# A change to a kernel

A Trainium2 kernel in raw Bass. Each change is traced through the code before it is run; then its result is given, and at the end why.

## The inputs

From the reference program:

~~~python
D_MODEL = 1024
BATCH = 1
SEQ = 512
DEPTH = 1
DEC_BATCH = 8
DEC_SEQ = 8
PAST_LEN = 4096
PAGE_SIZE = 128
D_MIX = D_MODEL
D_A = D_MIX // 2
D_B = D_MIX - D_A
DH_A = 128
H_A = D_A // DH_A
DH_B = 64
H_B = D_B // DH_B
CONV_W = 4
CHUNK = 64
R_DECAY = 64
R_AAA = 64
R_GATE = 128
D_A_IN = 4 * D_A + 2 * H_A
D_B_IN = 3 * D_B + R_DECAY + R_AAA + R_GATE
D_IN = D_A_IN + D_B_IN
N_EXPERTS = 16
N_GROUPS = 4
EXPERTS_PER_GROUP = N_EXPERTS // N_GROUPS
TOP_K = 2
D_EXP = 512
ALPHA = (2 * DEPTH) ** 0.25
BETA = (8 * DEPTH) ** -0.25
LN_EPS = 1e-5
GN_EPS_A = 1e-6
GN_EPS_B = 64e-5
kernel_name = 'hybrid_mlstm_rwkv7_moe_step'
_drawn_inputs = setup_inputs
def setup_inputs(seed: int = 0) -> dict:
    key = jax.random.key(seed)
    ks = iter(jax.random.split(key, 48))
    f32 = jnp.float32
    nrm = lambda shape, s=1.0: jax.random.normal(next(ks), shape, f32) * s
    return {
        'x_prompt': nrm((BATCH, SEQ, D_MODEL)),
        'x_sample': nrm((DEC_BATCH, DEC_SEQ, D_MODEL)),
        'state_mlstm_C': nrm((DEPTH, DEC_BATCH, H_A, DH_A, DH_A), 0.1),
        'state_mlstm_n': nrm((DEPTH, DEC_BATCH, H_A, DH_A), 0.1),
        'state_mlstm_m': nrm((DEPTH, DEC_BATCH, H_A)),
        'state_mlstm_conv': nrm((DEPTH, DEC_BATCH, CONV_W - 1, 2 * D_A)),
        'state_rwkv_S': nrm((DEPTH, DEC_BATCH, H_B, DH_B, DH_B), 0.1),
        'state_rwkv_shift': nrm((DEPTH, DEC_BATCH, D_B_IN)),
        'ln0_g': 1.0 + nrm((D_MODEL,), 0.02),
        'ln0_b': nrm((D_MODEL,), 0.02),
        'w_in': nrm((DEPTH, D_MODEL, D_IN), D_MODEL ** -0.5),
        'conv_w': nrm((DEPTH, CONV_W, 2 * D_A), CONV_W ** -0.5),
        'conv_b': nrm((DEPTH, 2 * D_A), 0.02),
        'b_i': nrm((DEPTH, H_A), 0.1),
        'b_f': 3.0 + nrm((DEPTH, H_A), 0.5),
        'gn_a_g': 1.0 + nrm((DEPTH, D_A), 0.02),
        'mu_shift': jax.random.uniform(next(ks), (DEPTH, D_B_IN), f32),
        'w0': jax.random.uniform(next(ks), (DEPTH, D_B), f32, minval=-4.0, maxval=0.0),
        'w2': nrm((DEPTH, R_DECAY, D_B), 0.5 * R_DECAY ** -0.5),
        'a0': nrm((DEPTH, D_B), 0.1),
        'a2': nrm((DEPTH, R_AAA, D_B), 0.5 * R_AAA ** -0.5),
        'g2': nrm((DEPTH, R_GATE, D_B), R_GATE ** -0.5),
        'k_k': 1.0 + nrm((DEPTH, D_B), 0.1),
        'k_a': 1.0 + nrm((DEPTH, D_B), 0.1),
        'r_k': nrm((DEPTH, H_B, DH_B), 0.1),
        'lnx_g': 1.0 + nrm((DEPTH, D_B), 0.02),
        'lnx_b': nrm((DEPTH, D_B), 0.02),
        'w_out': nrm((DEPTH, D_MIX, D_MODEL), BETA * D_MIX ** -0.5),
        'ln1_g': 1.0 + nrm((DEPTH, D_MODEL), 0.02),
        'ln1_b': nrm((DEPTH, D_MODEL), 0.02),
        'w_router': nrm((D_MODEL, N_EXPERTS), D_MODEL ** -0.5),
        'b_router': nrm((N_EXPERTS,), 0.01),
        'we_gate': nrm((DEPTH, N_EXPERTS, D_MODEL, D_EXP), D_MODEL ** -0.5),
        'we_up': nrm((DEPTH, N_EXPERTS, D_MODEL, D_EXP), D_MODEL ** -0.5),
        'we_down': nrm((DEPTH, N_EXPERTS, D_EXP, D_MODEL), BETA * D_EXP ** -0.5),
        'ln2_g': 1.0 + nrm((DEPTH, D_MODEL), 0.02),
        'ln2_b': nrm((DEPTH, D_MODEL), 0.02),
    }
def setup_inputs(seed=0):
    import zlib
    import numpy as np
    out = dict(_drawn_inputs(seed))
    spreads = {}
    factors = {'gn_a_g': 5.922, 'lnx_g': 8.0, 'lnx_b': 16.962, 'ln2_g': 8.645, 'ln2_b': 7.896}
    for name, (base, spread) in spreads.items():
        noise = np.random.default_rng([zlib.crc32(name.encode()), seed]).standard_normal(out[name].shape)
        drawn = base * np.exp(spread * noise) if base else spread * noise
        out[name] = jnp.asarray(drawn.astype(out[name].dtype))
    for name, factor in factors.items():
        out[name] = (out[name] * factor).astype(out[name].dtype)
    return out
~~~

## The kernel

This version passes the check below. Parts that the changes do not touch are left out, as marked.

~~~python
from contextlib import ExitStack
import math
import numpy as np
import concourse.bass as bass
import concourse.mybir as mybir
from concourse.alu_op_type import AluOpType as ALU
F32 = mybir.dt.float32
BF16 = mybir.dt.bfloat16
U32 = mybir.dt.uint32
ACT = mybir.ActivationFunctionType
AX = mybir.AxisListType
D, SEQ, NB, LS = 1024, 512, 8, 8
NS = NB * LS
N = SEQ + NS
TILES = SEQ // 128 + 1
PT = TILES - 1
KD = D // 128
DA, DB = 512, 512
HA, DHA = 4, 128
# ... lines 20 to 30 left out
def rows(i):
    return 128 if i < PT else NS
def cols(i):
    return slice(128 * i, 128 * i + rows(i))
def build(nc, dr, stage=9):
    with ExitStack() as ctx:
        def sem(name):
            return ctx.enter_context(nc.semaphore(name))
        arena = ctx.enter_context(nc.sbuf_tensor("arena", [128, 53200], F32))
        banks = ctx.enter_context(nc.psum_tensor("banks", [128, 4096], F32))
        bank = [banks[:, 512 * i:512 * i + 512] for i in range(8)]
        HALF = N // 2
        PAIR0 = 512 - HALF
        def pair(n):
            at = 1024 * (n % 2) + PAIR0
# ... lines 46 to 61 left out
        keep = Region(0, KEEP)
        ident = keep(128)
# ... lines 64 to 70 left out
        sel = keep(HA, 128)
        headsel = keep(2)
        seqmask = keep(NB)
        NPRM = 74
        prmc = keep(NPRM)
# ... lines 76 to 79 left out
        gn_a, lnx_g, lnx_b = keep(DA), keep(DB), keep(DB)
        hg = keep(TILES, D)
# ... lines 82 to 88 left out
        S = keep(NJ, 128)
# ... lines 90 to 95 left out
        woldb = keep(HA, 12)
        colg = keep(3, TILES, HA)
# ... lines 98 to 102 left out
        outs = keep(5, 128)
        mv = keep(TILES, 2)
        st6 = keep(2, 6)
        rstd = keep(TILES)
        ssum, sqs = keep(HB), keep(HB)
        diag = keep(6)
        prow = keep(128)
        ln_g = arena[:, arr_off(arr):arr_off(arr) + D]
        ln_b = arena[:, arr_off(arr) + D:arr_off(arr) + 2 * D]
        x = hg
        ln_rows, ln_cols = outs[0:16, 0, :], outs[:, 1, 0:16]
        t1 = Region(KEEP, T1)
        raw = [t1(604) for _ in range(2)]
        t1_after_raw = t1.at
# ... lines 117 to 121 left out
        shrows, cvrows, nrows = g(14, 128), g(8, 128), g(128)
        g = Region(t1_after_raw + N + DB + 585 + 14 * 128, T1)
        LI, LF, bb, mm, d0, d1, wsr, emt, ta_, tb_ = (g(N) for _ in range(10))
        m0r, mprev, blast, mlast, wold = g(8), g(12), g(12), g(12), g(12)
        gbias, gw = keep(2), g(KD, 64)
        assert g.at <= KEEP + T1
# ... lines 128 to 139 left out
        xwm = c.at
# ... lines 141 to 158 left out
        xT = t2(KD, N)
# ... lines 160 to 188 left out
        ones, before = (keep(64).bitcast(BF16) for _ in range(2))
# ... lines 190 to 204 left out
        for at in (KEEP + T1, arr_off(arr)):
# ... lines 206 to 220 left out
        q_ = Sems()
# ... lines 222 to 230 left out
        def wcol(n):
# ... lines 232 to 234 left out
            if n < 22 and what in (MV, MO):
                return (2 + what // MO) * DA + 128 * j
            if n < 22:
                return DA_IN + DB * (R_, K_, V_).index(what) + 128 * j
            return DA * ((n - 22) % 2) + 128 * ((n - 22) // 2)
# ... lines 240 to 252 left out
        def Q(c):
            return slice(32 * c, 32 * c + 32)
        LOW, HIGH = slice(0, 64), slice(64, 128)
        PAIRS = ((0, Q(0), Q(1)), (1, Q(2), Q(3)))
        def hooks(i, l):
            return ("Z", "U", "O", "G")[l] if i else None
        MU, CWR, CBR, KKR, KAR, W0R, A0R, RKR = 0, 14, 46, 54, 58, 62, 66, 70
# ... lines 260 to 265 left out
        def sa(ap):
            return ap[:, SEQ:N].rearrange("p (b t) -> p b t", b=NB)
        def wide(ap, n):
# ... lines 269 to 274 stand in the diff
                if i == 0:
                    for v, name in ((0, "ln0_g"), (1, "ln0_b")):
                        sp.dma_start(ln_rows[8 * v:8 * v + 8], flat(dr[name], KD)).then_inc(x_loaded[1], 16)
            for n in range(SLOTS):
                if n >= NW:
# ... lines 280 to 285 stand in the diff
                        sp.dma_start(dr["x_kept"][128 * i:128 * i + rows(i), :], x[0:rows(i), i, :]).then_inc(q_["x_kept"], 16)
                if n == 1:
                    for ap, name in ((ln_g, "ln0_g"), (ln_b, "ln0_b")):
# ... lines 289 to 292 left out
                    for ap, name, w in ((gn_a, "gn_a_g", DA), (lnx_g, "lnx_g", DB), (lnx_b, "lnx_b", DB)):
                        sp.dma_start(ap, brow(dr[name][0], w)).then_inc(q_["gn_loaded"], 16)
            stored = 0
            def store(dst, src, **kw):
                nonlocal stored
                stored += 1
                sp.dma_start(dst, src, **kw).then_inc(q_["stored"], 16)
# ... lines 300 to 308 left out
            store(dr["p_m"][0].rearrange("b h -> h b"), mrow[0:HA, 3:4], allow_slow_non_contiguous=True)
            store(dr["s_m"][0].rearrange("b h -> h b"), mrow[0:HA, 4:12], allow_slow_non_contiguous=True)
# ... lines 311 to 321 left out
            for h in range(HB):
                sp.wait_ge(q_["ss_read"], h + 1)
                store(dr["s_S"][0, :, h].rearrange("b v k -> v b k"), Sld[64 * (h % 2):64 * (h % 2) + 64, h // 2, :, :])
                if h == HB - 1:
                    sp.wait_ge(q_["ss_projected"], HB)
                    sp.wait_ge(q_["x_kept"], 16 * TILES)
                    for i in range(TILES):
                        sp.dma_start(xln[0:rows(i), i, :], dr["x_kept"][128 * i:128 * i + rows(i), :]).then_inc(q_["x_back"], 16)
            sp.wait_ge(q_["stored"], 16 * stored)
            sp.wait_ge(q_["hb_done"], TILES)
            for ap, src, w in ((l1g, dr["ln1_g"][0], D), (l1b, dr["ln1_b"][0], D), (l2g, dr["ln2_g"][0], D), (l2b, dr["ln2_b"][0], D), (brr, dr["b_router"], NE)):
                sp.dma_start(ap, brow(src, w)).then_inc(q_["x_back"], 16)
# ... lines 334 to 338 left out
            def expert_w(e_, p_):
                wgu, wd = wexp[p_]
                for g_, name in enumerate(("we_gate", "we_up")):
                    sp.dma_start(wgu[:, g_], dr[name][0, bass.ds(e_, 1)].rearrange("a (p k) c -> p (a k) c", k=KD)).then_inc(wgu_loaded[p_], 16)
# ... lines 343 to 375 left out
        def _(pool):
            step = [0]
            def link(ins):
                step[0] += 1
                ins.then_inc(q_["pool_step"], 1)
                pool.wait_ge(q_["pool_step"], step[0])
# ... lines 382 to 386 left out
            pool.nop().then_inc(q_["consts_made"], 1)
# ... lines 388 to 434 left out
            pool.nop().then_inc(q_["consts_made"], 1)
# ... lines 436 to 455 left out
            pool.memset(vext[:, :, :, 128:129], 1.0).then_inc(q_["consts_made"], 1)
# ... lines 457 to 464 left out
            pool.memset(qpad, 0.0).then_inc(q_["consts_made"], 1)
# ... lines 466 to 530 left out
            link(pool.tensor_tensor(ident2, ident[:, 0:64], ident[:, 64:128], ALU.add))
# ... lines 532 to 559 left out
        def _(act):
            step = [0]
            def link(ins):
# ... lines 563 to 581 stand in the diff
                for k in range(4):
                    v = bank[2 * (i % 2)][:, 128 * k:128 * k + rows(i)]
                    ins = act.activation(xT[:, k, cols(i)], v, ACT.Identity, bias=ln_cols[:, 8 + k:9 + k], scale=ln_cols[:, k:k + 1])
                ins.then_inc(q_["xt_ready"], 1)
            for i in range(TILES):
                n = rows(i)
# ... lines 588 to 597 stand in the diff
                act.wait_ge(q_["slot_projected"], n + 1)
                if k >= 2:
                    act.wait_ge(q_["raw_used"], k - 1)
                    act.wait_ge(q_["raw_collected"], k - 1)
                elif k == 0:
                    act.wait_ge(q_["consts_made"], 2)
                    act.wait_ge(q_["ln0_steps"], 3)
                rw, both_ = raw[k % 2], pair(n)
                A, B = both_[:, 0:SEQ], both_[:, SEQ:N]
                if n < 22:
                    sv = rw[:, 513:585].rearrange("p (b t) -> p b t", b=NB)
                    act.copy(sv[:, :, 0], shiftc[:, shift_tile(n), :])
                    act.copy(rw[:, 1:513], A)
                    act.copy(sv[:, :, 1:9], B.rearrange("p (b t) -> p b t", b=NB)).then_inc(q_["slot_read"], 1)
                else:
                    sv = rw[:, 515:603].rearrange("p (b t) -> p b t", b=NB)
                    c = 4 * ((n - 22) % 2) + (n - 22) // 2
                    if k < 16:
                        act.copy(rw[:, 0:3], resets[:, 0:SEQ:128][:, 0:3])
                    act.copy(sv[:, :, 0:3], convc[:, c, :].rearrange("p (b w) -> p b w", b=NB))
                    act.copy(rw[:, 3:515], A)
                    act.copy(sv[:, :, 3:11], B.rearrange("p (b t) -> p b t", b=NB)).then_inc(q_["slot_read"], 1)
            act.wait_ge(q_["gate_steps"], 1)
            act.activation(ta_[0:HA, :], ta_[0:HA, :], ACT.Exp).then_inc(q_["gate_exps"], 1)
            act.wait_ge(q_["gate_steps"], 2)
            act.activation(tb_[0:HA, :], ta_[0:HA, :], ACT.Ln).then_inc(q_["gate_exps"], 1)
            to_raw(0)
            act.wait_ge(q_["gate_steps"], 3)
            act.activation(wint[0:HA, :], wint[0:HA, :], ACT.Exp)
            act.activation(wsr[0:HA, :], wsr[0:HA, :], ACT.Exp)
# ... lines 628 to 641 stand in the diff
                act.activation(E2, L, ACT.Exp)
                act.activation(E3, L, ACT.Exp, scale=-1.0)
                act.activation(em[:, j, :], lmid[:, j, :], ACT.Exp).then_inc(q_["decays"], 1)
            def post(j):
                act.wait_ge(q_["post_projected"], j + 1)
                act.copy(bon[:, 0:PT, 2 * j:2 * j + 2], bank[7][:, 0:8].rearrange("p (i h) -> p i h", h=2))
                act.copy(bon[0:NS, PT, 2 * j:2 * j + 2], bank[7][0:NS, 8:10])
                act.copy(vtok[:, 0:PT, 128 * j:128 * j + 128], bank[6].rearrange("p (i f) -> p i f", i=PT))
                act.copy(vtok[0:NS, PT, 128 * j:128 * j + 128], bank[7][0:NS, 128:256]).then_inc(q_["post_read"], 1)
            def to_heads(j, what):
# ... lines 652 to 654 left out
                if what == MV:
                    act.copy(vext[:, 0:PT, j, 0:128], A)
                    act.copy(vext[0:NS, PT, j, 0:128], B).then_inc(q_["slot_read"], 1)
                else:
                    if j == 0:
                        act.wait_ge(q_["x_kept"], 16 * TILES)
                    act.activation(hg[:, 0:PT, 128 * j:128 * j + 128], A, ACT.Tanh, scale=0.5)
# ... lines 662 to 667 stand in the diff
                    post(j - 1)
                to_raw(slot_of(j, V_))
                act.wait_ge(q_["lora_projected"], j + 1)
                if j:
                    act.wait_ge(q_["rwkv_made"], j)
                for dst, A, B, hb in ((ld, bank[4], bank[5][:, 0:NS], HW0), (a_, bank[6], bank[7][:, 256:256 + NS], HA0)):
                    act.activation(dst[:, 0:SEQ], A[:, :], ACT.Tanh, bias=dprm[:, hb + j:hb + j + 1], scale=0.5)
                    ins = act.activation(dst[:, SEQ:N], B, ACT.Tanh, bias=dprm[:, hb + j:hb + j + 1], scale=0.5)
# ... lines 676 to 679 left out
                act.activation(nrm[:, 0:SEQ], bank[4][:, :], ACT.Sqrt)
                act.activation(nrm[:, SEQ:N], bank[5][:, 0:NS], ACT.Sqrt).then_inc(q_["norms"], 1)
            def silu_tanh(k):
                act.wait_ge(q_["raw_used"], 15 + k)
                act.activation(th, zc, ACT.Tanh, scale=0.5).then_inc(q_["silu_tanh"], 1)
            def head_std(h):
                act.wait_ge(q_["ha_moments"], h + 1)
                act.activation(rstd, mv[:, :, 1], ACT.Sqrt).then_inc(q_["ha_std"], 1)
            def unit(h):
# ... lines 689 to 691 left out
                for i in range(TILES):
                    n = rows(i)
                    src = bank[6][:, 128 * i:128 * i + 128] if i < PT else bank[7][0:NS, 0:128]
                    ins = act.activation(kw[0:n, i, :], src, ACT.Copy, scale=colg[0:n, 1, i, h:h + 1])
# ... lines 696 to 701 left out
                for i in range(TILES):
                    n = rows(i)
                    src = bank[6][:, 128 * i:128 * i + 128] if i < PT else bank[7][0:NS, 128:192]
                    ins = act.activation(dm[0:n, i, 0:n], src, ACT.Exp, bias=colg[0:n, 0, i, h:h + 1])
# ... lines 706 to 714 left out
                act.copy(hh[0:NS, PT, :], bank[5][0:NS, 129:258]).then_inc(q_["num_read"], 1)
# ... lines 716 to 735 left out
            def recur(i, what):
# ... lines 737 to 739 left out
                if what == "Z":
                    act.wait_ge(q_["z_projected"], i + 1)
                    act.copy(Zs[0:n], bank[6][0:n, :]).then_inc(q_["z_read"], 1)
                if what == "O":
                    act.wait_ge(q_["o_projected"], i + 1)
                    act.copy(hg[0:n, i, DA:D], bank[6 if i < PT else 4][0:n, :]).then_inc(q_["o_read"], 1)
                if what == "G":
                    act.wait_ge(q_["hb_moments"], i + 1)
                    act.activation(sqs[0:n], sqs[0:n], ACT.Sqrt, scale=1.0 / DHB).then_inc(q_["hb_std"], 1)
            def gate_copy(i):
# ... lines 750 to 752 left out
                act.copy(gate_b[0:rows(i)], bank[7][0:rows(i), :]).then_inc(q_["gate_read"], 1)
            def h_copy(i):
                n = rows(i)
                at = (6, 6, 0)[i] if i < 3 else 4
# ... lines 757 to 763 left out
            for i in range(TILES):
# ... lines 765 to 774 left out
                if i < PT:
# ... lines 776 to 781 left out
                    act.copy(X64[i % 2][Q(1), :, Q(0)], bank[2][Q(1), 0:256].rearrange("p (h s) -> p h s", h=HB)).then_inc(q_["inverse_copied"], 1)
                    recur(i - 1, hooks(i, 2))
                    act.wait_ge(q_["inverse_projected"], 4 * i + 3)
                    act.copy(W64[HIGH], bank[4][HIGH, :].rearrange("p (h s) -> p h s", h=HB)).then_inc(q_["inverse_copied"], 1)
# ... lines 786 to 790 left out
                for l in range(LV):
                    for q in range(2):
                        if l:
                            act.wait_ge(q_["w_projected"], ix(l, q) + 1)
                            act.copy(W[q][0:n, :, 0:n], bank[q][0:n, :].rearrange("p (h t) -> p h t", h=4)[:, :, 0:n]).then_inc(q_["w_read"], 1)
# ... lines 796 to 798 left out
            for j in range(NJ):
# ... lines 800 to 802 left out
                act.copy(SsT[64:128, j], bank[2 * (j % 2) + 1][64:128, :].rearrange("p (b v) -> p b v", b=NB)).then_inc(q_["st_read"], 1)
            act.wait_ge(q_["sample_turned"], 3)
            act.copy(zt, bank[6].rearrange("p (j v t) -> p j v t", j=NJ, v=2)).then_inc(q_["exps_done"], 1)
# ... lines 806 to 810 left out
            def row_std(stat, n):
                act.wait_ge(q_["ln_moments"], TILES + stat)
                act.activation(rstd[0:n, 0:1], mv[0:n, 0, 1:2], ACT.Sqrt).then_inc(q_["ln_std"], 1)
# ... lines 814 to 842 left out
            def expert(it, p_, last=False):
                e_ = 2 * it + p_
                A, B = bank[2 * p_], bank[2 * p_ + 1]
                for hf, (dst, src) in enumerate(((hsl[:, NARROW], B[:, 0:128]), (hsl[:, WIDE], A[:, 0:256]))):
                    act.wait_ge(q_["hidden"], 2 * e_ + hf + 1)
                    act.wait_ge(q_["hid_ready"], 2 * e_ + hf + 1)
                    act.activation(dst, src, ACT.Silu).then_inc(q_["hid_silu"], 1)
# ... lines 850 to 854 left out
                act.copy(ysb[:, 512:768], bank[5][:, 0:256]).then_inc(q_["y_slots_ready"], 1)
# ... lines 856 to 859 left out
                for r in range(4):
                    act.dma_start(slots[64:96, 256 * r:256 * r + 256], ysb[Q(r), 512:768]).then_inc(q_["y_stored"], 16)
# ... lines 862 to 867 left out
            with act.If(over):
                act.wait_ge(q_["combined"], TILES)
                for i in range(TILES):
                    n = rows(i)
                    act.wait_ge(q_["all_turned"], i + 1)
                    for q in range(2):
                        v = bank[6 + q].rearrange("p (a b) -> p a b", a=4)[:, :, 0:n]
                        ins = act.copy(dxT[:, 4 * q:4 * q + 4, cols(i)], v)
# ... lines 876 to 882 left out
            for i in range(TILES):
                n = rows(i)
                act.wait_ge(q_["ln_moments"], 2 * TILES + i + 1)
                act.activation(rstd[0:n, i:i + 1], mv[0:n, i, 1:2], ACT.Sqrt).then_inc(q_["ln_std"], 1)
        @block.vector
        def _(dve):
            step = [0]
            def link(ins):
                step[0] += 1
                ins.then_inc(q_["dve_step"], 1)
                dve.wait_ge(q_["dve_step"], step[0])
# ... lines 894 to 900 stand in the diff
                n = rows(i)
                for q in range(2):
                    ins = dve.bn_stats(out=st2[0:n, q, :], in_=x[0:n, i, 512 * q:512 * q + 512])
                link(ins)
                link(dve.bn_aggr(out=mv[0:n, i, :], in_=st2[0:n]))
                dve.tensor_scalar(mv[0:n, i, 1:2], mv[0:n, i, 1:2], 1e-5, None, ALU.add).then_inc(q_["ln_moments"], 1)
            def x_scales(i):
                n = rows(i)
                dve.wait_ge(q_["ln_std"], i + 1)
# ... lines 910 to 915 stand in the diff
                    ins = dve.tensor_scalar(xT[:, k, cols(i)], v, ln_cols[:, k:k + 1], ln_cols[:, 8 + k:9 + k], ALU.mult, ALU.add)
                ins.then_inc(q_["xt_high"], 1)
            def x_kept(i):
                n = rows(i)
                xi = x[0:n, i, :]
                dve.wait_ge(q_["ln0_loaded"], 32)
                dve.wait_ge(q_["x_turned"], i + 2)
# ... lines 923 to 940 stand in the diff
            dve.tensor_copy(convc, bank[4][:, 186:378].rearrange("p (a b) -> p a b", a=8))
            dve.tensor_copy(ncol, bank[4][:, 378:410]).then_inc(q_["ln0_steps"], 1)
            dve.wait_ge(q_["ln0_steps"], 3)
            dve.tensor_scalar(dprm[:, HW0:HW0 + 4], prmc[:, W0R:W0R + 4], 0.5, None, ALU.mult)
            dve.tensor_scalar(dprm[:, HA0:HA0 + 4], prmc[:, A0R:A0R + 4], 0.5, None, ALU.mult)
            link(dve.tensor_scalar(dprm[:, OMKA:OMKA + 4], prmc[:, KAR:KAR + 4], -1.0, 1.0, ALU.mult, ALU.add))
            def shift(n, dst):
                dve.wait_ge(q_["slot_read"], n + 1)
                k = raw_of(n)
                rw, m = raw[k % 2], P(MU + shift_tile(n))
# ... lines 951 to 955 left out
                dve.wait_ge(q_["raw_used"], k + 1)
            def gate_rows():
# ... lines 958 to 967 stand in the diff
                dve.tensor_scalar(ta_[R], ta_[R], 1.0, None, ALU.add).then_inc(q_["gate_steps"], 1)
                dve.wait_ge(q_["gate_exps"], 2)
                link(dve.scalar_tensor_tensor(out=LF[R], in0=LF[R], scalar=0.0, in1=tb_[R], op0=ALU.min, op1=ALU.subtract))
                dve.wait_ge(q_["consts_made"], 2)
                dve.tensor_tensor_scan(bb[R], resets[R], LF[R], 0.0, ALU.mult, ALU.add)
                dve.tensor_copy(d0[R], LF[R])
                dve.tensor_copy(d1[R], LI[R])
                link(dve.tensor_tensor(mprev[R, 4:12], LF[R, SEQ:N:LS], m0r[R], ALU.add))
                link(dve.tensor_tensor(d1[R, SEQ:N:LS], mprev[R, 4:12], LI[R, SEQ:N:LS], ALU.max))
                link(dve.memset(d0[R, SEQ:N:LS], NEG))
                link(dve.tensor_tensor_scan(mm[R], d0[R], d1[R], 0.0, ALU.add, ALU.max))
                dve.memset(mprev[R, 0:1], 0.0)
                dve.tensor_copy(mprev[R, 1:4], mm[R, 127:384:128])
                dve.tensor_copy(mprev[R, 4:12], m0r[R])
                for dst, src in ((blast, bb), (mlast, mm)):
                    dve.tensor_copy(dst[R, 0:4], src[R, 127:SEQ:128])
                    ins = dve.tensor_copy(dst[R, 4:12], src[R, SEQ + LS - 1:N:LS])
                link(ins)
                dve.tensor_copy(mrow[R], mlast[R])
                link(dve.tensor_tensor(blast[R], blast[R], mlast[R], ALU.subtract))
                dve.tensor_tensor(wold[R], blast[R], mprev[R], ALU.add)
                link(dve.tensor_tensor(rbm[R], bb[R], mm[R], ALU.subtract))
                dve.tensor_tensor(pr(wint[R]), pr(rbm[R]), wide(mprev[R, 0:4], 128), ALU.add)
                dve.tensor_tensor(sa(wint[R]), sa(rbm[R]), wide(mprev[R, 4:12], LS), ALU.add)
                link(dve.tensor_tensor(LI[R], LI[R], bb[R], ALU.subtract))
# ... lines 993 to 1002 stand in the diff
            dve.wait_ge(q_["lora_in"], 1)
            dve.tensor_scalar(sgl, sgl, 0.5, 0.5, ALU.mult, ALU.add)
            c1 = 0.5 * SQRT_E
# ... lines 1006 to 1011 stand in the diff
                dve.tensor_tensor(sq, kk, kk, ALU.mult).then_inc(q_["squares"], 1)
                dve.wait_ge(q_["tanhs"], j + 1)
# ... lines 1014 to 1031 left out
                link(dve.tensor_scalar(tmp, a_, P(KAR + j), dprm[:, OMKA + j:OMKA + j + 1], ALU.mult, ALU.add))
                link(dve.tensor_tensor(kr2, kr, tmp, ALU.mult))
                dve.tensor_tensor(kap[:, j, :], kr2, E3, ALU.mult)
                dve.scalar_tensor_tensor(out=nrm, in0=r_, scalar=P(RKR + j), in1=kr2, op0=ALU.mult, op1=ALU.mult).then_inc(q_["rwkv_made"], 1)
            def conv_tap(h, p_, t):
                n, k = 22 + 2 * h + p_, 14 + 2 * h + p_
                rw, c = raw[k % 2], 4 * p_ + h
                if t == 0:
                    dve.wait_ge(q_["slot_read"], n + 1)
                    link(dve.tensor_scalar(zc[:, 0:600], rw[:, 0:600], P(CWR + c), P(CBR + c), ALU.mult, ALU.add))
                    return
                ins = dve.scalar_tensor_tensor(out=zc[:, 0:600], in0=rw[:, t:600 + t], scalar=P(CWR + 8 * t + c), in1=zc[:, 0:600],
# ... lines 1044 to 1063 left out
            def head_norm(h, part):
# ... lines 1065 to 1071 left out
                if part == 1:
# ... lines 1073 to 1076 left out
                    dve.tensor_scalar(mv[:, :, 1], mv[:, :, 1], 1e-6, None, ALU.add).then_inc(q_["ha_moments"], 1)
# ... lines 1078 to 1086 left out
            def unit(h):
# ... lines 1088 to 1092 left out
                dve.wait_ge(q_["consts_made"], 4)
# ... lines 1094 to 1127 left out
                for b in range(NB):
                    src = (bank[5], bank[6], bank[7])[b // 3][:, 129 * (b % 3):129 * (b % 3) + 129]
# ... lines 1130 to 1196 left out
            for i in range(TILES):
# ... lines 1198 to 1201 left out
                for s_ in range(4):
                    q, w = s_ // 2, s_ % 2
                    dve.wait_ge(q_["grams"], 4 * i + s_ + 1)
                    for odd in range(2):
                        src = bank[2 * (s_ % 3) + odd][0:n, :].rearrange("p (h v t) -> p h v t", h=2, v=2)[:, :, :, 0:n]
# ... lines 1207 to 1266 left out
            def norm_rows(y, n, stat):
# ... lines 1268 to 1271 left out
                dve.tensor_scalar(mv[0:n, 0, 1:2], mv[0:n, 0, 1:2], 1e-5, None, ALU.add).then_inc(q_["ln_moments"], 1)
# ... lines 1273 to 1275 left out
                dve.scalar_tensor_tensor(out=y, in0=y, scalar=rstd[0:n, 0:1], in1=l1b[0:n], op0=ALU.mult, op1=ALU.add).then_inc(q_["ln1_done"], 1)
# ... lines 1277 to 1412 left out
            def last_moments(i):
# ... lines 1414 to 1419 left out
                dve.tensor_scalar(mv[0:n, i, 1:2], mv[0:n, i, 1:2], 1e-5, None, ALU.add).then_inc(q_["ln_moments"], 1)
                link(dve.scalar_tensor_tensor(out=y, in0=y, scalar=mv[0:n, i, 0:1], in1=l2g[0:n], op0=ALU.subtract, op1=ALU.mult))
            def last_gain(i):
# ... lines 1423 to 1425 left out
                link(dve.reciprocal(rstd[0:n, i:i + 1], rstd[0:n, i:i + 1]))
                dve.scalar_tensor_tensor(out=y, in0=y, scalar=rstd[0:n, i:i + 1], in1=l2b[0:n], op0=ALU.mult, op1=ALU.add).then_inc(q_["y_ready"], 1)
# ... lines 1428 to 1456 left out
            step[0] = steps_before
            with dve.Else():
# ... lines 1459 to 1464 stand in the diff
            for i in range(TILES):
                n = rows(i)
                pe.wait_ge(q_["x_normed"], i + 1)
                if i >= 2:
                    pe.wait_ge(q_["xt_ready"], i - 1)
                    pe.wait_ge(q_["xt_high"], i - 1)
# ... lines 1471 to 1489 stand in the diff
                if n >= 2:
                    pe.wait_ge(q_["slot_read"], n - 1)
                A, B = bank[2 * (n % 2)], bank[2 * (n % 2) + 1]
                w = wring[:, n % NW]
                if 2 <= n < 22 and (n - 2) % 5 in (MV, MO):
                    for i in range(TILES):
                        dst = A[:, 128 * i:128 * i + 128] if i < PT else B[0:NS, 0:128]
                        for k in range(KD):
                            ins = pe.matmul(dst, xT[:, k, cols(i)], w[:, k, :], start=k == 0, stop=k == KD - 1)
                else:
                    out = pair(n)
                    for k in range(KD):
                        for c in (slice(0, HALF), slice(HALF, N)):
                            ins = pe.matmul(out[:, c], w[:, k, :], xT[:, k, c], start=k == 0, stop=k == KD - 1)
                ins.then_inc(q_["slot_projected"], 1)
            def both(A, B, lhs, rhs):
                pe.matmul(A, lhs, rhs[:, 0:SEQ], start=True, stop=True)
# ... lines 1507 to 1520 stand in the diff
                    pe.matmul(bank[7][0:rows(i), 2 * i:2 * i + 2], nrm[:, cols(i)], headsel, start=True, stop=True)
                for i in range(TILES):
                    dst = bank[6][:, 128 * i:128 * i + 128] if i < PT else bank[7][0:NS, 128:256]
                    ins = pe.transpose(dst, vr[:, cols(i)], ident)
# ... lines 1525 to 1536 stand in the diff
                    pe.wait_ge(q_["post_read"], j)
                both(bank[4][:, :], bank[5][:, 0:NS], w2a2[0:64, 128 * j:128 * j + 128], wlal[0:64])
# ... lines 1539 to 1543 left out
            def unit(h):
# ... lines 1545 to 1550 left out
                pe.wait_ge(q_["gate_exps"], 3)
                both(bank[4][:, :], bank[5][:, 0:NS], sel[0:HA, h, :], wint[0:HA]).then_inc(q_["rows_spread"], 1)
                pe.wait_ge(q_["qk_ready"], 2 * h + 2)
                for i in range(TILES):
                    dst = bank[6][:, 128 * i:128 * i + 128] if i < PT else bank[7][0:NS, 0:128]
                    ins = pe.transpose(dst, kT[h % 2][:, cols(i)], ident)
# ... lines 1557 to 1560 left out
                pe.matmul(bank[6][:, :], sel[0:HA, h, :], rbm[0:HA, 0:SEQ], start=True, stop=False)
                pe.matmul(bank[6].rearrange("p (i t) -> p i t", i=PT), ident, neg_p.unsqueeze(1).to_broadcast([128, PT, 128]), start=False, stop=True)
                pe.matmul(bank[7][0:NS, 128:192], sel[0:HA, h, 0:NS], rbm[0:HA, SEQ:N], start=True, stop=False)
                pe.matmul(bank[7][0:NS, 128:192], ident[0:NS, 0:NS], neg_s[0:NS], start=False, stop=True).then_inc(q_["log_weights"], 1)
                pe.wait_ge(q_["q_scaled"], h + 1)
                for i in range(TILES):
                    kq = bank[4][:, 128 * i:128 * i + 128] if i < PT else bank[5][0:NS, NS:2 * NS]
                    ins = pe.matmul(kq, kT[h % 2][:, cols(i)], qT[h % 2][:, cols(i)], start=True, stop=True)
# ... lines 1569 to 1621 left out
            pe.transpose(bank[4][0:36, 0:128], nnew.rearrange("p b h -> p (b h)"), ident).then_inc(q_["sample_turned"], 1)
            pe.wait_ge(q_["sample_written"], 1)
            def recur(i, what):
# ... lines 1625 to 1682 left out
                if what == "G":
# ... lines 1684 to 1687 left out
                    pe.matmul(bank[7][0:n, :], sgl[:, cols(i)], g2w, start=True, stop=True).then_inc(q_["g_projected"], 1)
            def turn_h(i):
                n = rows(i)
                at = (6, 6, 0)[i] if i < 3 else 4
# ... lines 1692 to 1819 left out
            def mix(i):
# ... lines 1821 to 1829 left out
                at = 2 * (i % 2) if i else 4
# ... lines 1831 to 1888 left out
            def expert(it, p_, last=False):
# ... lines 1890 to 1903 left out
                pe.transpose(bank[5][:, 256:384], hid[:, NARROW], ident).then_inc(q_["hid_turned"], 1)
# ... lines 1905 to 1956 left out
def flat(src, n):
    v = src[0] if len(src.shape) > 1 else src
    if len(v.shape) == 2:
        w = v.shape[1]
        return v.rearrange("a (b f) -> (a b) f", f=128) if w >= 128 else v.rearrange("(a b) c -> a (b c)", b=128 // w)
    return v.rearrange("(a f) -> a f", f=128)
# ... lines 1963 to 1979 left out
    arrays, dr = {}, {}
    for name in INS:
        arrays[name] = np.ascontiguousarray(inputs[name])
        dr[name] = nc.dram_tensor(name, arrays[name].shape, F32, kind="ExternalInput").ap()
    for name, shape in OUTS:
        dr[name] = nc.dram_tensor(name, shape, F32, kind="ExternalOutput").ap()
    for name, shape in SCRATCH.items():
        dr[name] = nc.dram_tensor(name, shape, F32, kind="Internal").ap()
# ... lines 1988 to 1990 left out
~~~

## The check

Each version is built for the chip and then run in the instruction-level simulator with its race detector on. The run must end, and the outputs must be finite and agree with the reference within bounds. A version can fail by a data race, a semaphore race, a deadlock, NaN or inf, wrong values, a read of memory that it has not written, or a refusal by the build. The simulator fills memory that was never written with NaN and refuses most reads of bytes that still belong to an earlier tile. The race detector takes semaphore waits and drains, with what follows from them, as order. Queue order serves between TensorE's matmuls and transposes, except in the row-tile case below; on another engine it does not order a compute instruction's write after an earlier compute instruction's read, whatever the distance. It also counts as data races, when nothing orders them, two engines on one PSUM bank and 32-partition quadrant, reads included; two matmuls from different row tiles of one tiling mode into one bank and quadrant; and two Pool instructions in which different Q7 cores both read or both write the same 16 partitions, the cores being counted from each operand's start partition. A wait on an engine's compute instruction covers its earlier compute instructions. Most reads of SBUF or PSUM bytes last written under another tensor's name are refused, padding included.

## Change 1, to the kernel above

~~~diff
--- before.py
+++ after.py
@@ -269,6 +269,20 @@
             return ap.unsqueeze(2).to_broadcast([ap.shape[0], ap.shape[1], n])
         @block.sync
         def _(sp):
+            def small_loads():
+                sp.dma_start(shrows[0:NB, :, :], dr["state_rwkv_shift"][0].rearrange("b (a f) -> b a f", f=128)).then_inc(q_["hist_loaded"], 16)
+                sp.dma_start(cvrows[0:24, :, :], dr["state_mlstm_conv"][0].rearrange("b w (a f) -> (b w) a f", f=128)).then_inc(q_["hist_loaded"], 16)
+                sp.dma_start(nrows[0:NB * HA, :], dr["state_mlstm_n"][0].rearrange("b h d -> (b h) d")).then_inc(q_["hist_loaded"], 16)
+                for k, (name, at) in enumerate((("mu_shift", MU), ("conv_w", CWR), ("conv_b", CBR), ("k_k", KKR),
+                                                ("k_a", KAR), ("w0", W0R), ("a0", A0R), ("r_k", RKR))):
+                    src = dr[name]
+                    n = int(np.prod(src.shape)) // 128
+                    sp.dma_start(prow[at:at + n, :], flat(src, n)).then_inc(q_["hist_loaded"], 16)
+                sp.wait_ge(q_["ln0_steps"], 1)
+                for v, name in ((0, "b_i"), (1, "b_f")):
+                    sp.dma_start(gw[:, :, 32 * v:32 * v + HA], dr["w_in"][0, :, 4 * DA + HA * v:4 * DA + HA * v + HA].rearrange("(k p) c -> p k c", p=128)).then_inc(q_["gate_loaded"], 16)
+                    sp.dma_start(gbias[0:HA, v:v + 1], dr[name].rearrange("a h -> h a"), allow_slow_non_contiguous=True).then_inc(q_["gate_loaded"], 16)
+                sp.dma_start(m0r[0:HA, :], dr["state_mlstm_m"][0].rearrange("b h -> h b"), allow_slow_non_contiguous=True).then_inc(q_["gate_loaded"], 16)
             for i in range(TILES):
                 src = dr["x_prompt"][0, 128 * i:128 * i + 128, :] if i < PT else dr["x_sample"].rearrange("b t d -> (b t) d")
                 sp.dma_start(x[0:rows(i), i, :], src).then_inc(x_loaded[i], 16)
@@ -280,6 +294,8 @@
                     sp.wait_ge(q_["slot_projected"], n - NW + 1)
                 c = wcol(n)
                 sp.dma_start(wring[:, n % NW, :, :], dr["w_in"][0, :, c:c + 128].rearrange("(k p) c -> p k c", p=128)).then_inc(w_loaded[n % NW], 16)
+                if n == 0:
+                    small_loads()
                 if n == 5:
                     sp.wait_ge(q_["ln0_done"], TILES)
                     for i in range(TILES):
@@ -563,19 +579,8 @@
                 step[0] += 1
                 ins.then_inc(q_["act_step"], 1)
                 act.wait_ge(q_["act_step"], step[0])
-            act.wait_ge(q_["ln0_steps"], 1)
-            for v, name in ((0, "b_i"), (1, "b_f")):
-                act.dma_start(gw[:, :, 32 * v:32 * v + HA], dr["w_in"][0, :, 4 * DA + HA * v:4 * DA + HA * v + HA].rearrange("(k p) c -> p k c", p=128)).then_inc(q_["gate_loaded"], 16)
-                act.dma_start(gbias[0:HA, v:v + 1], dr[name].rearrange("a h -> h a"), allow_slow_non_contiguous=True).then_inc(q_["gate_loaded"], 16)
-            act.dma_start(m0r[0:HA, :], dr["state_mlstm_m"][0].rearrange("b h -> h b"), allow_slow_non_contiguous=True).then_inc(q_["gate_loaded"], 16)
-            act.dma_start(shrows[0:NB, :, :], dr["state_rwkv_shift"][0].rearrange("b (a f) -> b a f", f=128)).then_inc(q_["hist_loaded"], 16)
-            act.dma_start(cvrows[0:24, :, :], dr["state_mlstm_conv"][0].rearrange("b w (a f) -> (b w) a f", f=128)).then_inc(q_["hist_loaded"], 16)
-            act.dma_start(nrows[0:NB * HA, :], dr["state_mlstm_n"][0].rearrange("b h d -> (b h) d")).then_inc(q_["hist_loaded"], 16)
-            for k, (name, at) in enumerate((("mu_shift", MU), ("conv_w", CWR), ("conv_b", CBR), ("k_k", KKR),
-                                            ("k_a", KAR), ("w0", W0R), ("a0", A0R), ("r_k", RKR))):
-                src = dr[name]
-                n = int(np.prod(src.shape)) // 128
-                act.dma_start(prow[at:at + n, :], flat(src, n)).then_inc(q_["hist_loaded"], 16)
+            act.wait_ge(q_["consts_made"], 1)
+            act.activation(rstd[0:1, 0:1], ident[0:1, 0:1], ACT.Sqrt)
             def xt_low(i):
                 act.wait_ge(q_["x_turned"], i + 2)
                 act.wait_ge(q_["ln0_steps"], 2)
@@ -588,10 +593,10 @@
                 xi = x[0:n, i, :]
                 act.wait_ge(q_["ln_moments"], i + 1)
                 act.activation(rstd[0:n, i:i + 1], mv[0:n, i, 1:2], ACT.Sqrt).then_inc(q_["ln_std"], 1)
+                act.wait_ge(q_["x_scaled"], i + 1)
+                act.activation(xi, xi, ACT.Identity, bias=mv[0:n, i, 0:1], scale=rstd[0:n, i:i + 1]).then_inc(q_["x_normed"], 1)
                 if i:
                     xt_low(i - 1)
-                act.wait_ge(q_["x_scaled"], i + 1)
-                act.activation(xi, xi, ACT.Identity, bias=mv[0:n, i, 0:1], scale=rstd[0:n, i:i + 1]).then_inc(q_["x_normed"], 1)
             xt_low(PT)
             def to_raw(n):
                 k = raw_of(n)
@@ -628,14 +633,15 @@
             act.activation(emt[0:HA, :], mm[0:HA, :], ACT.Exp, scale=-1.0)
             act.activation(wold[0:HA, :], wold[0:HA, :], ACT.Exp).then_inc(q_["gate_exps"], 1)
             to_raw(1)
-            act.wait_ge(q_["gates_on_pe"], 3)
-            for a in range(3):
-                act.copy(colg[:, a, 0:PT, :], bank[5][:, 20 * a:20 * a + 16].rearrange("p (i h) -> p i h", h=HA))
-                act.copy(colg[0:NS, a, PT, :], bank[5][0:NS, 20 * a + 16:20 * a + 20])
-            act.copy(woldb, bank[5][:, 64:112].rearrange("p (h c) -> p h c", h=HA)).then_inc(q_["gate_exps"], 1)
             act.wait_ge(q_["shifted"], 2)
             act.activation(wlal[0:64, :], wlal[0:64, :], ACT.Tanh)
             act.activation(sgl, sgl, ACT.Tanh, scale=0.5).then_inc(q_["lora_in"], 1)
+            def gate_columns():
+                act.wait_ge(q_["gates_on_pe"], 3)
+                for a in range(3):
+                    act.copy(colg[:, a, 0:PT, :], bank[5][:, 20 * a:20 * a + 16].rearrange("p (i h) -> p i h", h=HA))
+                    act.copy(colg[0:NS, a, PT, :], bank[5][0:NS, 20 * a + 16:20 * a + 20])
+                act.copy(woldb, bank[5][:, 64:112].rearrange("p (h c) -> p h c", h=HA)).then_inc(q_["gate_exps"], 1)
             def exps(j):
                 act.wait_ge(q_["decay_args"], j + 1)
                 act.activation(E1, tmp, ACT.Exp)
@@ -662,6 +668,8 @@
                     act.activation(hg[0:NS, PT, 128 * j:128 * j + 128], B, ACT.Tanh, scale=0.5).then_inc(q_["slot_read"], 1)
             for j in range(NJ):
                 to_raw(slot_of(j, R_))
+                if j == 0:
+                    gate_columns()
                 to_raw(slot_of(j, K_))
                 to_heads(j, MV)
                 if j:
@@ -894,7 +902,6 @@
             dve.memset(gw, 0.0).then_inc(q_["ln0_steps"], 1)
             link(dve.memset(mv, 1.0))
             link(dve.memset(colg, 1.0))
-            dve.memset(hg[64:128, PT, :], 0.0)
             st2 = st6
             def x_moments(i):
                 dve.wait_ge(x_loaded[i], 48 if i == 1 else 16)
@@ -910,6 +917,10 @@
                 link(dve.reciprocal(rstd[0:n, i:i + 1], rstd[0:n, i:i + 1]))
                 dve.scalar_tensor_tensor(out=mv[0:n, i, 0:1], in0=mv[0:n, i, 0:1], scalar=-1.0, in1=rstd[0:n, i:i + 1], op0=ALU.mult, op1=ALU.mult).then_inc(q_["x_scaled"], 1)
             def xt_high(i):
+                if i == 0:
+                    dve.wait_ge(q_["x_turned"], 1)
+                    dve.tensor_copy(ln_cols, bank[5][:, 0:16]).then_inc(q_["ln0_steps"], 1)
+                    dve.wait_ge(q_["ln0_steps"], 2)
                 dve.wait_ge(q_["x_turned"], i + 2)
                 for k in range(4, KD):
                     v = bank[2 * (i % 2) + 1][:, 128 * (k - 4):128 * (k - 4) + rows(i)]
@@ -923,18 +934,14 @@
                 link(dve.tensor_tensor(xi, xi, ln_g[0:n], ALU.mult))
                 dve.tensor_tensor(xi, xi, ln_b[0:n], ALU.add).then_inc(q_["ln0_done"], 1)
             x_moments(0)
-            dve.wait_ge(q_["x_turned"], 1)
-            dve.tensor_copy(ln_cols, bank[5][:, 0:16]).then_inc(q_["ln0_steps"], 1)
-            dve.wait_ge(q_["ln0_steps"], 2)
+            dve.memset(hg[64:128, PT, :], 0.0)
             for i in range(TILES):
+                x_scales(i)
                 if i + 1 < TILES:
                     x_moments(i + 1)
-                x_scales(i)
                 if i:
                     xt_high(i - 1)
             xt_high(PT)
-            for i in range(3):
-                x_kept(i)
             dve.wait_ge(q_["gates_on_pe"], 1)
             dve.tensor_copy(prmc, bank[4][:, 0:NPRM])
             dve.tensor_copy(shiftc, bank[4][:, 74:186].rearrange("p (a b) -> p a b", a=14))
@@ -958,10 +965,11 @@
                 R = slice(0, HA)
                 dve.wait_ge(q_["gates_on_pe"], 2)
                 dve.wait_ge(q_["gate_loaded"], 80)
-                dve.tensor_scalar(LI[R, 0:SEQ], bank[6][R, :], gbias[R, 0:1], None, ALU.add)
-                dve.tensor_scalar(LI[R, SEQ:N], bank[7][R, 0:NS], gbias[R, 0:1], None, ALU.add)
-                dve.tensor_copy(LF[R, 0:SEQ], bank[6][32:32 + HA, :])
-                link(dve.tensor_copy(LF[R, SEQ:N], bank[7][32:32 + HA, 0:NS]))
+                for half in range(2):
+                    c = slice(HALF * half, HALF * half + HALF)
+                    dve.tensor_scalar(LI[R, c], bank[6][32 * half:32 * half + HA, 0:HALF], gbias[R, 0:1], None, ALU.add)
+                    ins = dve.tensor_copy(LF[R, c], bank[6][64 + 32 * half:64 + 32 * half + HA, 0:HALF])
+                link(ins)
                 link(dve.tensor_scalar(LF[R], LF[R], gbias[R, 1:2], None, ALU.add))
                 dve.scalar_tensor_tensor(out=ta_[R], in0=LF[R], scalar=-1.0, in1=LF[R], op0=ALU.mult, op1=ALU.min).then_inc(q_["gate_steps"], 1)
                 dve.wait_ge(q_["gate_exps"], 1)
@@ -993,10 +1001,9 @@
                 dve.tensor_tensor(pr(wsr[R]), pr(LI[R]), wide(blast[R, 0:4], 128), ALU.add)
                 dve.tensor_tensor(sa(wsr[R]), sa(LI[R]), wide(blast[R, 4:12], LS), ALU.add).then_inc(q_["gate_steps"], 1)
             gate_rows()
-            for i in range(3, TILES):
+            for i in range(TILES):
                 x_kept(i)
             dve.wait_ge(q_["gn_loaded"], 96)
-            dve.wait_ge(q_["gates_on_pe"], 3)
             shift(0, wlal)
             shift(1, sgl)
             dve.nop().then_inc(q_["shifted"], 2)
@@ -1006,6 +1013,8 @@
             for j in range(NJ):
                 if j:
                     dve.wait_ge(q_["post_projected"], j)
+                else:
+                    dve.wait_ge(q_["gates_on_pe"], 3)
                 shift(slot_of(j, R_), r_)
                 shift(slot_of(j, K_), kr)
                 link(dve.tensor_scalar(kk, kr, P(KKR + j), None, ALU.mult))
@@ -1459,6 +1468,14 @@
                 last_norms(combine)
         @block.tensor
         def _(pe):
+            def histories():
+                pe.wait_ge(q_["hist_loaded"], 128 + 48)
+                pe.transpose(bank[4][:, 0:NPRM], prow[0:NPRM, :], ident[0:NPRM, 0:NPRM])
+                for t in range(14):
+                    pe.transpose(bank[4][:, 74 + 8 * t:82 + 8 * t], shrows[0:NB, t, :], ident[0:NB, 0:NB])
+                for t in range(8):
+                    pe.transpose(bank[4][:, 186 + 24 * t:210 + 24 * t], cvrows[0:24, t, :], ident[0:24, 0:24])
+                pe.transpose(bank[4][:, 378:410], nrows[0:32, :], ident[0:32, 0:32]).then_inc(q_["gates_on_pe"], 1)
             pe.wait_ge(q_["consts_made"], 1)
             pe.wait_ge(x_loaded[1], 48)
             pe.transpose(bank[5][:, 0:16], ln_rows, ident[0:16, 0:16]).then_inc(q_["x_turned"], 1)
@@ -1471,19 +1488,15 @@
                 for k in range(KD):
                     ins = pe.transpose(bank[2 * (i % 2) + k // 4][:, 128 * (k % 4):128 * (k % 4) + n], x[0:n, i, 128 * k:128 * k + 128], ident[0:n, 0:n])
                 ins.then_inc(q_["x_turned"], 1)
-            pe.wait_ge(q_["hist_loaded"], 128 + 48)
-            pe.transpose(bank[4][:, 0:NPRM], prow[0:NPRM, :], ident[0:NPRM, 0:NPRM])
-            for t in range(14):
-                pe.transpose(bank[4][:, 74 + 8 * t:82 + 8 * t], shrows[0:NB, t, :], ident[0:NB, 0:NB])
-            for t in range(8):
-                pe.transpose(bank[4][:, 186 + 24 * t:210 + 24 * t], cvrows[0:24, t, :], ident[0:24, 0:24])
-            pe.transpose(bank[4][:, 378:410], nrows[0:32, :], ident[0:32, 0:32]).then_inc(q_["gates_on_pe"], 1)
+                if i == PT - 1:
+                    histories()
             pe.wait_ge(q_["xt_ready"], TILES)
             pe.wait_ge(q_["xt_high"], TILES)
             pe.wait_ge(q_["gate_loaded"], 80)
             for k in range(KD):
-                pe.matmul(bank[6][0:64, :], gw[:, k, :], xT[:, k, 0:SEQ], start=k == 0, stop=k == KD - 1)
-                ins = pe.matmul(bank[7][0:64, 0:NS], gw[:, k, :], xT[:, k, SEQ:N], start=k == 0, stop=k == KD - 1)
+                for q in range(4):
+                    half = q % 2
+                    ins = pe.matmul(bank[6][Q(q), 0:HALF], gw[:, k, 32 * (q // 2):32 * (q // 2) + 32], xT[:, k, HALF * half:HALF * half + HALF], start=k == 0, stop=k == KD - 1)
             ins.then_inc(q_["gates_on_pe"], 1)
             def slot(n):
                 pe.wait_ge(w_loaded[n % NW], 16 * (n // NW + 1))
@@ -1507,14 +1520,14 @@
                 return pe.matmul(B, lhs, rhs[:, SEQ:N], start=True, stop=True)
             slot(0)
             slot(1)
-            pe.wait_ge(q_["gate_exps"], 3)
-            for a, src in enumerate((LI, wsr, emt)):
-                for i in range(TILES):
-                    pe.transpose(bank[5][0:rows(i), 20 * a + 4 * i:20 * a + 4 * i + 4], src[0:HA, cols(i)], ident[0:HA, 0:HA])
-            for h in range(HA):
-                ins = pe.matmul(bank[5][:, 64 + 12 * h:76 + 12 * h], sel[0:HA, h, :], wold[0:HA, :], start=True, stop=True)
-            ins.then_inc(q_["gates_on_pe"], 1)
-            pe.wait_ge(q_["gate_exps"], 4)
+            def gate_columns():
+                pe.wait_ge(q_["gate_exps"], 3)
+                for a, src in enumerate((LI, wsr, emt)):
+                    for i in range(TILES):
+                        pe.transpose(bank[5][0:rows(i), 20 * a + 4 * i:20 * a + 4 * i + 4], src[0:HA, cols(i)], ident[0:HA, 0:HA])
+                for h in range(HA):
+                    ins = pe.matmul(bank[5][:, 64 + 12 * h:76 + 12 * h], sel[0:HA, h, :], wold[0:HA, :], start=True, stop=True)
+                ins.then_inc(q_["gates_on_pe"], 1)
             def post(j):
                 pe.wait_ge(q_["rwkv_made"], j + 1)
                 for i in range(TILES):
@@ -1525,12 +1538,15 @@
                 ins.then_inc(q_["post_projected"], 1)
             for j in range(NJ):
                 slot(slot_of(j, R_))
+                if j == 0:
+                    gate_columns()
                 slot(slot_of(j, K_))
                 slot(slot_of(j, MV))
                 if j:
                     post(j - 1)
                 slot(slot_of(j, V_))
                 if j == 0:
+                    pe.wait_ge(q_["gate_exps"], 4)
                     pe.wait_ge(q_["lora_in"], 1)
                 else:
                     pe.wait_ge(q_["norms"], j)
~~~

### Trace

1. Hunks, in order.
 - SP gains `small_loads()`: DMAs into shrows, cvrows, nrows, prow (`hist_loaded`), then gw, gbias, m0r (`gate_loaded`), called after slot 0's weights.
 - ACT loses those DMAs and gains a `Sqrt` of ident into `rstd[0:1, 0:1]`.
 - ACT normalises tile i before `xt_low(i - 1)`.
 - ACT's colg/woldb copies move from before `shifted` to after `to_raw(slot_of(0, R_))`.
 - DVE's memset of `hg[64:128, PT, :]` moves after `x_moments(0)`; the ln_cols copy moves into `xt_high(0)`; `x_scales(i)` precedes `x_moments(i + 1)`; all five `x_kept` follow `gate_rows()`.
 - Gate projection uses four quadrants of bank 6, 288 columns each; `gate_rows` reads them.
 - DVE's wait on `gates_on_pe` 3 moves past the two shifts.
 - PE's `histories()` (bank 4) moves after tile 3's transposes; `gate_columns()` (bank 5) moves after slot R of j = 0, and the `gate_exps` 4 wait to the LoRA projection.

2. `small_loads`. Do the counts match? `hist_loaded` gets 3 + 8 DMAs, 176 = `128 + 48`. `gate_loaded` gets 2 + 2 + 1, 80. The old code put everything behind `ln0_steps` 1, and the history loads now go before it. That increment is on `dve.memset(gw, 0.0)`, the first DVE compute, and only gw is both cleared and loaded. The new order keeps `sp.wait_ge(q_["ln0_steps"], 1)` ahead of the gw loads, so the zero padding columns land first. The memset depends on nothing from SP, so SP cannot stick there.

3. SP's later waits. At n = 5 SP waits `ln0_done` 5, now entirely after `gate_rows`. `gate_rows` needs `gate_exps` 3, for which ACT runs `to_raw(0)`, needing slot 0 only. Slot 0's weights are issued before `small_loads`; `ln_g` and `ln_b` are issued at n = 1. Neither waits on n = 5. No cycle.

4. ACT's warm-up. `act.wait_ge(q_["consts_made"], 1)` is the same wait under which PE reads ident, so the read has data. It writes one element of rstd. The next ACT write there is `act.activation(rstd[0:n, i:i + 1], ...)` at i = 0 after `ln_moments` 1, with no semaphore from the first. Is this a race? It is a write after a write on one engine. The Trainium skill gives ScalarE a strict FIFO queue; the check's stated exclusion is a write after an earlier read, and the warm-up does not read rstd. DVE's reciprocal waits `ln_std` 1, which covers both ACT writes. The printed rules do not name this same-engine pair explicitly; it stays as the residual risk.

5. Normalisation pipeline, by hand.
 - DVE: `x_moments(0)`, memset, `x_scales(0)` (needs `ln_std` 1), `x_moments(1)`; i = 1: `x_scales(1)`, `x_moments(2)`, `xt_high(0)`.
 - ACT: i = 0: Sqrt, wait `x_scaled` 1, normalise; i = 1: Sqrt after `ln_moments` 2, normalise after `x_scaled` 2, then `xt_low(0)`, needing `x_turned` 2 and `ln0_steps` 2.
 - PE: ln rows give `x_turned` 1, tile 0 gives 2, tile 1 gives 3; tile 2 waits `xt_ready` 1 and `xt_high` 1.
 DVE's `xt_high(0)` raises `ln0_steps` to 2 without needing ACT's `xt_low`, so ACT proceeds. Middle trip i = 2: `x_scales(2)` needs `ln_std` 3, which ACT issues after `xt_low(0)`; closed. Last, i = 4: `x_normed` 5 precedes `xt_low(3)`, and `xt_high(3)` needs `x_turned` 5, from tile 3. The pipeline drains with `xt_low(PT)`, `xt_high(PT)`.

6. Hazards there. `st2` is reused after `link(bn_aggr)`. `mv` columns differ by i. ACT reads banks 0/2 and DVE banks 1/3; PE reuses them behind both counters. The moved memset touches partitions 64 to 127 of tile PT, while its load, transposes and moments touch 0 to 63.

7. `histories()` at i = 3. It writes bank 4 only. Bank 5's ln transpose is read by DVE in `xt_high(0)`. Tile 4 waits `xt_ready` 3 and `xt_high` 3, independent of `gates_on_pe`. DVE reads bank 4 after `gates_on_pe` 1, unchanged; `ln0_steps` still runs 1, 2, 3, all from DVE.

8. Gate projection. HALF = 288. q = 0: gw columns 0:32, half 0, partitions 0; q = 1: same weights, half 1, partitions 32; q = 2: weights 32:64, half 0, partitions 64; q = 3: half 1, partitions 96. DVE reads LI from `32 * half` and LF from `64 + 32 * half`; these match. Does `start` in one group clear another? The Trainium skill limits `first_mm` on a 32-partition output to that quadrant, and each group owns one. All use 128 contraction rows, hence one row tile and distinct column tiles. The PSUM tensor and the SBUF pointer scalar `gbias[R]` are different memories, so starts at 32 or 96 do not make a two-SBUF-quadrant operand. `link(ins)` on the final copy covers the earlier ones.

9. Moved gate columns. PE: slots 0, 1, R, `gate_columns` (wait `gate_exps` 3), K. ACT reaches `gate_exps` 3 after `to_raw(0)`; slot 1 needs no read, and slot 2 needs `slot_read` 1. ACT next does `to_raw(1)`, waits `shifted` 2, the tanhs, `to_raw(R)`, then waits `gates_on_pe` 3. DVE's shifts need `slot_read` 1 and 2 and no longer wait for `gates_on_pe` 3. Therefore `shifted` does not depend on the later PE block; no cycle. `gate_exps` still rises in order to 4.

10. Is any gate row overwritten early? Shifts 0 and 1 write wlal and sgl before PE has read LI, wsr, emt, wold. The gate-row region begins at `t1_after_raw + N + DB + 585 + 14 * 128`, past the space reserved after raw; definitions of wlal, sgl and the shift scratch are left out, so no overlap can be shown. Writes to r_, kr and later follow `dve.wait_ge(q_["gates_on_pe"], 3)`. cvrows and nrows may overlap LI and LF, but LI is written after `gates_on_pe` 2, past the PE reads.

11. Bank 5 and the LoRA. PE writes banks 4 and 5 (and the second LoRA pair ACT reads, 6 and 7) after `gate_exps` 4 and `lora_in` 1. The first covers ACT's bank 5 reads; the second follows `shifted`, hence DVE's bank 6 reads in `gate_rows`. Slots R, K, MV, V stay in banks 0 to 3.

12. `x_kept` moved late. It rewrites hg after `x_turned` i + 2; ACT's first `Tanh` write to hg waits `x_kept` 80.

13. Weighing: no certain fault found. The riskiest new access is the double write of rstd on ACT, closed by the FIFO queue and by `ln_std` for DVE; next is the early shift into buffers whose addresses are not printed. The forecast is a pass.

Verdict before the run: it passes the check (chance of passing: 82 in 100).

### Result

The version failed with a data race.

~~~text
RaceCondition: Single-core race (core 0)
WRITE(arena) without proper synchronization with prior op WRITE(arena) which is Activation instruction #1, but this WRITE is only synchronized with Activation instructions through #0.
Prior Instruction I-884 : ACT Activation wait:S[consts_made]>=1 out=[dt.float32@arena_set+26252:[[53200, 1], [1, 1]]] in=[dt.float32@arena_set:[[53200, 1], [1, 1]], 0, 1, 0] func=ActivationFunctionType.Sqrt 
Current Instruction I-886 : ACT Activation wait:S[ln_moments]>=1 out=[dt.float32@arena_set+26252:[[53200, 128], [1, 1]]] in=[dt.float32@arena_set+26231:[[53200, 128], [1, 1]], 0, 1, 0] func=ActivationFunctionType.Sqrt  update:S[ln_std]++1
~~~

## Trying a fix

Step 4 named this pair as its residual risk. I-884 is the added warm-up `Sqrt` and I-886 is tile 0's `Sqrt`; both write `arena_set+26252`, `rstd` column 0. `ln_moments` orders neither ACT write. Waiting through ACT's printed `link` supplies the order and keeps the warm-up.

~~~diff
--- before.py
+++ after.py
@@ -581,5 +581,5 @@
                 act.wait_ge(q_["act_step"], step[0])
             act.wait_ge(q_["consts_made"], 1)
-            act.activation(rstd[0:1, 0:1], ident[0:1, 0:1], ACT.Sqrt)
+            link(act.activation(rstd[0:1, 0:1], ident[0:1, 0:1], ACT.Sqrt))
             def xt_low(i):
                 act.wait_ge(q_["x_turned"], i + 2)
~~~

The warm-up raises `act_step` and ACT waits for that count before tile 0's `Sqrt`, so the first write has ended. The wait depends only on `consts_made`, so it adds no cycle. Every later `link` shares `step`, so its counts move along; a left-out wait on an absolute `act_step` count is unlikely. The early shifts into buffers at unprinted addresses could still hide a second race, but a pass is likelier. Chance of passing: 82 in 100.

The patched version passed the check.

The run confirms the missing order. The patched version was not run on a chip. The `link` cures the fault and gives up no part of the change. The same wait could stand just before tile 0's `Sqrt`. "`ln_moments` orders neither ACT write" is too wide: I-886 is ordered after DVE's increment, but not after I-884.

## Why change 1 failed

The check's text grants queue order between TensorE's matmuls and transposes, except in the row-tile case; an ACT write over bytes of an earlier ACT write needs a wait or a drain. Before the change no warm-up wrote `rstd`, so no such pair existed there.

Chip: the Trainium skill calls ScalarE's queue strict FIFO and warns of stale same-engine reads after writes without a semaphore. If the warm-up landed last, one row's `rstd` would be wrong. Harm is unclear, not run.

The trace in hindsight. Step 4 found the exact pair and asked the right question, then left it open as "the residual risk". Step 13 closed it by "the FIFO queue and by `ln_std` for DVE". Neither orders the two writes for the check: FIFO is queue order, and `ln_std` orders DVE after ACT, as step 4 said, not one ACT write after the other.

Step 4 was right that the check's stated exclusion is "a write after an earlier read" and that it does not name this write pair. But the check lists as order semaphore waits and drains, and queue order between TensorE's matmuls and transposes, except in the row-tile case, so nothing in it protected the pair. The printed code showed it: no `then_inc` on the warm-up, no `link`, and a following wait on a DVE counter.

Step 3 is wrong that `gate_rows` needs `gate_exps` 3: its printed lines wait for `gate_exps` 1 and 2, which ACT raises before `to_raw(0)`; its conclusion that there is no cycle stands. Step 13 ranked the early shifts next; the patched version keeps those lines and passes, so no fault was reported there.

To carry over. When a warm-up instruction is added on an engine other than TensorE, give its dummy result bytes that nothing else uses, or check that a drain or a wait that covers the warm-up itself stands before the next access there; a wait on another engine's counter that does not follow from the warm-up is not enough, and under this check ACT queue order does not order two writes.
